# A change to a kernel

A Trainium2 kernel in raw Bass. Each change is traced through the code before it is run; then its result is given, and at the end why.

## The inputs

From the reference program:

~~~python
D_MODEL = 1024
BATCH = 1
SEQ = 256
DEPTH = 2
N_CONV_LAYERS = DEPTH // 2
N_ATTN_LAYERS = DEPTH - N_CONV_LAYERS
N_HEADS = 8
HEAD_DIM = D_MODEL // (2 * N_HEADS)
V_HEAD_DIM = 2 * HEAD_DIM
CONV_WIDTH = 31
FFN_CONV_WIDTH = 3
D_FF = ((8 * D_MODEL // 3 + 255) // 256) * 256
N_BUCKETS = 32
MAX_DISTANCE = 128
MAX_EXACT = N_BUCKETS // 2
Q_BLOCK = 128
EPS = 1e-6
N_MIXERS = 2
CHUNK = 64
RMS_EPS = 1e-6
RWKV_HEAD = 64
RWKV_HEADS = D_MODEL // RWKV_HEAD
DECAY_LORA = max(32, int(round(1.8 * D_MODEL ** 0.5 / 32)) * 32)
A_LORA = max(32, int(round(1.8 * D_MODEL ** 0.5 / 32)) * 32)
GATE_LORA = max(32, int(round(0.6 * D_MODEL ** 0.8 / 32)) * 32)
GN_EPS = 64e-5
N_SHIFT_MIX = 6
SGU_BLOCK = 128
D_SGU = D_MODEL
SGU_GROUPS = 8
SGU_GROUP_DIM = D_SGU // SGU_GROUPS
LN_EPS = 1e-5
D_FF_2 = -(-8 * D_MODEL // (3 * 256)) * 256
N_A = (DEPTH + 1) // N_MIXERS + (0 if N_MIXERS == 2 else 0)
N_B = DEPTH // N_MIXERS
_drawn_inputs = setup_inputs
def setup_inputs(seed=0):
    out = dict(first_inputs(seed))
    for name, value in second_inputs(seed + 1).items():
        if name != "x":
            out[name + "_2"] = value
    return out
def setup_inputs(seed=0):
    import zlib
    import numpy as np
    out = dict(_drawn_inputs(seed))
    spreads = {}
    factors = {'cm_b1': 2.966, 'rwkv_gn_b_2': 3.584, 'sgu_b_in_2': 4.847, 'sgu_ln_b_2': 8.0}
    for name, (base, spread) in spreads.items():
        noise = np.random.default_rng([zlib.crc32(name.encode()), seed]).standard_normal(out[name].shape)
        drawn = base * np.exp(spread * noise) if base else spread * noise
        out[name] = __import__('jax').numpy.asarray(drawn.astype(out[name].dtype))
    for name, factor in factors.items():
        out[name] = (out[name] * factor).astype(out[name].dtype)
    return out
~~~

## The kernel

This version passes the check below. Parts that the changes do not touch are left out, as marked.

~~~python
from contextlib import ExitStack
import math
import numpy as np
import concourse.bass as bass
from concourse import mybir
F32 = mybir.dt.float32
F32R = mybir.dt.float32r
ALU = mybir.AluOpType
ACT = mybir.ActivationFunctionType
AX_X = mybir.AxisListType.X
ds = bass.ds
P = 128
D = 1024
T = 256
DC = D // P
# ... lines 16 to 28 left out
RH = 16
# ... lines 30 to 84 left out
PARAMS = [
# ... lines 86 to 88 left out
    ("norm_g2", 64), ("mix", 48), ("w0", 8), ("a0", 8), ("k_k", 8), ("k_a", 8), ("r_k", 8),
# ... lines 90 to 145 left out
def program(nc, w8, w11, wmod, par, con, xin, relb, crow, lora_in, lora_out, sgu_ws, sgu_bs, out):
    scratch = nc.dram_tensor("rel_bias_rows", (HEADS, 384), F32, kind="Internal").ap()
    with ExitStack() as ctx:
        used = {}
        def S(name):
            if name not in used:
                used[name] = ctx.enter_context(nc.semaphore(name))
            return used[name]
# ... lines 154 to 248 left out
        K_ = at(6, "K_", [P, DC, T])
# ... lines 250 to 256 left out
        KK = at(13, "KK", [P, DC, T])
# ... lines 258 to 263 left out
        kk_tok, gn_root, gn_tok = inv[:, 1, 0:2 * RH], root[:, 0, 0:2 * RH], products[:, 0:2 * RH]
# ... lines 265 to 293 left out
        ps01, ps23, ps45 = (ctx.enter_context(nc.psum_tensor(n, [P, 1024], F32)) for n in ("ps01", "ps23", "ps45"))
        PS = [x[:, 512 * n:512 * (n + 1)] for x in (ps01, ps23, ps45) for n in range(2)]
# ... lines 296 to 299 left out
        def col(name, n=0):
            return par_sb[:, COL[name] + n:COL[name] + n + 1]
# ... lines 302 to 372 left out
        def wait(eng, sem, value):
            if isinstance(value, int) and value <= 0:
                return
            eng.wait_ge(sem, value)
# ... lines 377 to 409 left out
        def _(sp):
            sp.dma_start(cond[0:1], crow).then_inc(S("c_landed"), 16)
            def load_mod(m, s):
                wait(sp, mod_done, slot_free(m, s) if isinstance(m, int) else m)
# ... lines 414 to 418 left out
            def load_unit(name, i, r):
                kt = TILES[name]
                src = w8 if kt == KT else w11
                wait(sp, lo_made, START[name] - 3 + r + 4 * i)
# ... lines 423 to 498 left out
        def _(pe):
# ... lines 500 to 509 left out
            def to_waves(c):
                pe.wait_ge(S("dft_lo"), u_lo(c))
                wait(pe, S("spectrum_made"), c)
# ... lines 513 to 524 left out
            def from_waves(c):
                pe.wait_ge(S("dft_lo"), p_lo(c))
                wait(pe, S("cv_ready"), c)
# ... lines 528 to 544 left out
            def filter_waves():
# ... lines 546 to 554 left out
                for c in range(DC):
                    wait(pe, S("dft_hi"), c if c >= 2 else 0)
# ... lines 557 to 561 left out
            def two_units(name, oh, ol, fresh, after_chunk, beside):
                start = START[name]
                for r in range(2):
                    pe.wait_ge(lo_made, start + r + 1)
                    if not fresh:
                        wait(pe, evac_done, start + r - 3)
# ... lines 568 to 582 left out
            def layer(name, oh, ol, between=None, peel_first=False, fresh=False, after_chunk=None, beside=0, amid=None,
# ... lines 584 to 586 left out
                def body(i, last):
# ... lines 588 to 593 left out
                    for r in range(2 if both else 0, SLOTS):
# ... lines 595 to 598 left out
                        if not (fresh and isinstance(i, int) and i == 0):
                            wait(pe, evac_done, u - 3)
# ... lines 601 to 734 left out
            def scores(n):
# ... lines 736 to 739 left out
                wait(pe, S("att_exp"), 2 * n - 2)
# ... lines 741 to 748 left out
            def turn_probs(m):
                pe.wait_ge(S("att_probs"), m + 1)
                wait(pe, S("aT_copied"), m)
# ... lines 752 to 759 left out
            def weigh_values(m):
                pe.wait_ge(S("v_copied"), 2 * (m // 2) + 2)
                pe.wait_ge(S("aT_copied"), m + 1)
                wait(pe, S("o_copied"), m)
# ... lines 764 to 783 left out
            def attend(s):
                if s % 2 == 0 and s >= 6:
                    wait(pe, S("o_copied"), s - 3)
# ... lines 787 to 798 left out
            for u in range(DC):
# ... lines 800 to 802 left out
                wait(pe, S("v_copied"), 2 * u - 2)
# ... lines 804 to 842 left out
            spread_inverse(("x", 3), 1)
            keep_busy(3, 7)
            layer("ffn1_up", OH, OL, together=True)
            out_layer("ffn1_down", GH, GL, 3, 6)
            norm(4, 7)
            keep_busy(1, 7)
            spread_inverse(("x", 4), 1)
            keep_busy(12, 7)
            def half_sums(src, c, tb):
                return pe.matmul(PS[4][:, RH * tb + 2 * c:RH * tb + 2 * c + 2], src[:, tb * P:(tb + 1) * P], heads_ones[:, 0:P:RN],
                                 start=True, stop=True)
            def spread_halves(dst, by_token, c):
                for tb in range(2):
                    for b in range(2):
                        one = by_token[:, RH * tb + 2 * c + b:RH * tb + 2 * c + b + 1]
                        ins = pe.matmul(dst[RN * b:RN * (b + 1), tb * P:(tb + 1) * P], one.to_broadcast([P, RN]), ident,
                                        start=True, stop=True)
                return ins
            def kk_sum(c):
                pe.wait_ge(S("kksq_ready"), c + 1)
                half_sums((root, inv)[c % 2][:, 0], c, 0)
                half_sums((root, inv)[c % 2][:, 0], c, 1).then_inc(S("kk_summed"), 1)
            def kk_sums(i, r):
                if 4 * i + r >= 2:
                    kk_sum(4 * i + r - 2)
            layer("rw_k", OH, OL, kk_sums, beside=P, together=True)
            pe.wait_ge(S("late_landed"), 96)
            pe.wait_ge(evac_done, START["rw_k"] + 6)
            kk_sum(DC - 2)
            for k in range(DC):
                for j in range(2):
                    pe.wait_ge(S("xs_ready"), DC * j + k + 1)
                    ins = pe.matmul(PS[j][LORA * j:LORA * (j + 1), 0:T], l1[:, k, LORA * j:LORA * (j + 1)], xs[j][:, k],
                                    start=(k == 0), stop=(k == DC - 1))
                    if k == DC - 1:
                        ins.then_inc(S("lora1_done"), 1)
            kk_sum(DC - 1)
            pe.wait_ge(evac_done, START["rw_r"])
            def gate_first(chunks):
                for k in chunks:
                    pe.wait_ge(S("xs_ready"), 2 * DC + k + 1)
                    ins = pe.matmul(PS[2][:, 0:T], l1[:, k, 2 * LORA:2 * LORA + P], xs[2][:, k], start=(k == 0), stop=(k == DC - 1))
                    if k == DC - 1:
                        ins.then_inc(S("lora1_done"), 1)
            def gate_rest():
                for k in range(DC):
                    rows = slice(REST * (k % 4), REST * (k % 4 + 1))
                    ins = pe.matmul(PS[3][rows, 0:T], l1[:, k, 2 * LORA + P:2 * LORA + P + REST], xs[2][:, k],
                                    start=(k < 4), stop=(k >= 4))
                ins.then_inc(S("lora1_done"), 1)
            def second_factors(c):
                for b in range(2):
                    rows = slice(LORA * b, LORA * (b + 1))
                    if 2 <= c < DC - 1:
                        pe.wait_ge(S("lora2_used"), 2 * (c - 2) + b + 1)
                    elif c == DC - 1:
                        pe.wait_ge(S("lora1_used"), 3)
                    else:
                        pe.wait_ge(S("lora1_used"), b + 1)
                    pe.matmul(pair_banks(c)[b][:, 0:T], l2[rows, c * P:(c + 1) * P], root[rows, 0], start=True, stop=True
                              ).then_inc(S("lora2_done"), 1)
            pe.wait_ge(S("lora1_used"), 2)
            second_factors(0)
            second_factors(1)
            gate_first(range(0, 4))
            second_factors(2)
            second_factors(3)
            gate_first(range(4, DC))
            gate_rest()
            second_factors(4)
            second_factors(5)
            second_factors(6)
            second_factors(7)
            pe.wait_ge(S("lora1_used"), 4)
            pe.matmul(PS[3][:, T:2 * T], fold, rest_parts, start=True, stop=True).then_inc(S("lora1_done"), 1)
            pe.wait_ge(S("lora2_used"), 2 * 5 + 2)
            def kk_spreads(i, r):
                k = 4 * i + r
                if k == 0:
                    pe.wait_ge(S("lora2_used"), 2 * DC)
# ... lines 923 to 931 stand in the diff
                    for q in range(4):
                        for j in range(NB):
                            for tb, b in ((0, 2 * half_of + odd), (1, 2 * half_of + 1 - odd)):
                                rows, c, blk = rows_of(b), 4 * half_of + q, slice(BLK * j, BLK * (j + 1))
                                ins = pe.matmul(PS[4 + tb][blk, (4 * b + q) * BLK:(4 * b + q + 1) * BLK],
                                                Bt_[rows, c, tb * P + BLK * j:tb * P + BLK * (j + 1)],
                                                AR[rows, c, tb, 0, blk], start=True, stop=True)
                                if (q, j) == (3, NB - 1):
                                    ins.then_inc(S("dg_made"), 1)
            def decayed_products(tb, g):
                wait(pe, S("at_copied"), 4 * tb + g)
                for q in range(4):
                    for b in (g, g + 1):
                        c = 4 * (b // 2) + q
                        ins = pe.matmul(PS[6 + b % 2][:, q * P:(q + 1) * P], Bt_[rows_of(b), c, tb * P:(tb + 1) * P],
                                        AR[rows_of(b), c, tb, 0], start=True, stop=True)
                        if q == 3:
                            ins.then_inc(S("at_done"), 1)
            def receptance(i, r):
                kk_spreads(i, r)
                if 4 * i + r == 6:
                    pe.wait_ge(S("ara_made"), 2)
                    pe.wait_ge(S("bt_made"), 2)
                    diagonal_products(0)
            layer("rw_r", RH2, RL2, receptance, peel_first=True, peel_all=True)
            pe.wait_ge(S("ara_made"), 4)
            pe.wait_ge(S("bt_made"), 4)
            diagonal_products(1)
            def second_products(i, r):
                if 4 * i + r < 4:
                    decayed_products(*PAIRS[4 * i + r])
            layer("rw_v", OH, OL, second_products, peel_first=True)
            pe.wait_ge(evac_done, START["rw_out"])
            def rw_src(g, q):
                if g < 4:
                    return V_[:, 4 * (g % 2) + q, (g // 2) * P:(g // 2 + 1) * P]
                return (Bt_ if g < 6 else Kt_)[:, 4 * (g % 2) + q, 0:P]
            pe.wait_ge(S("kt_made"), 4)
            for g in range(8):
                wait(pe, S("rwt_copied"), g - 3)
                for q in range(4):
                    if g < 4:
                        ins = pe.matmul(PS[g % 4][:, q * P:(q + 1) * P], rw_src(g, q), centre, start=True, stop=True)
                    else:
                        ins = pe.transpose(PS[g % 4][:, q * P:(q + 1) * P], rw_src(g, q), ident)
                ins.then_inc(S("rwt_done"), 1)
            def gram(tb, g, qs, even_k, odd_k, even_b, odd_b):
                to = (g, even_k, even_b), (g + 1, odd_k, odd_b)
                for q in qs:
                    n = q - qs[0]
                    for b, pk, pb in to:
                        rows, tok, c = rows_of(b), slice(tb * P, (tb + 1) * P), 4 * (b // 2) + q
                        pe.matmul(PS[pk[n // 2]][:, (n % 2) * T:(n % 2 + 1) * T], Kt_[rows, c, tok],
                                  AR[rows, c, tb].rearrange("p a t -> p (a t)"), start=True, stop=True)
                    for b, pk, pb in to:
                        rows, tok, c = rows_of(b), slice(tb * P, (tb + 1) * P), 4 * (b // 2) + q
                        ins = pe.matmul(PS[pb][:, n * P:(n + 1) * P], Bt_[rows, c, tok], AR[rows, c, tb, 1],
                                        start=True, stop=True)
                        if q == qs[-1]:
                            ins.then_inc(S("gram_done"), 1)
            def half_gram(h):
                gram(0, 0, (2 * h, 2 * h + 1), (4,), (6,), 5, 7)
            def pair_gram(k):
                gram(*PAIRS[k], (0, 1, 2, 3), (0, 1), (4, 5), 2, 6)
            def first_x(tb):
                pe.wait_ge(S("tm_made"), 1)
                for n in range(RH * tb, RH * (tb + 1)):
                    for p, (a, m) in enumerate(HALVES):
                        ins = pe.matmul(PS[2 * tb + p][m:m + BLK, (n % RH) * BLK:(n % RH + 1) * BLK], AT[a:m, n, m:m + BLK],
                                        Tm[a:m, n, 0:BLK], start=True, stop=True)
                ins.then_inc(S("level_done"), 1)
            def first_t(tb):
                pe.wait_ge(S("tt_made"), 1)
                pe.wait_ge(S("level_by_act"), tb + 2)
                pe.wait_ge(S("level_by_dve"), tb + 1)
                for n in range(RH * tb, RH * (tb + 1)):
                    to = slice((n % RH) * BLK, (n % RH + 1) * BLK)
                    for p, (a, m) in enumerate(HALVES):
                        pe.matmul(PS[2 * tb + p][a:m, to], X32[m:m + BLK, n], TTd[m:m + BLK, n],
                                  start=True, stop=True)
# ... lines 1012 to 1163 left out
            for c in range(DC):
                wait(pe, S("gn_scaled"), c // 2 - 2)
                spread_halves(PS[5 + c // 2 % 3][:, c % 2 * T:(c % 2 + 1) * T], gn_tok, c).then_inc(S("gn_spread"), 1)
# ... lines 1167 to 1195 left out
            def spatial(g):
                wait(pe, S("sgu_used"), g - 3)
# ... lines 1198 to 1211 left out
        def _(act):
            def weights_hi(name, i, r, kt):
# ... lines 1214 to 1216 left out
                wait(act, mm_done, u - 3)
# ... lines 1218 to 1308 left out
            def conv_ffn_up(name, l):
                def evacuate(i, r, u):
# ... lines 1311 to 1315 left out
                    wait(act, S("prod_made"), pair - 1)
# ... lines 1317 to 1362 left out
            def conv_out(c):
                act.wait_ge(S("dft_summed"), SUMMED["from", c])
                act.activation(cv[:, c], PS[7][:, 0:T], ACT.Identity, bias=col("cm_dwb", c)).then_inc(S("cv_ready"), 1)
            def conv_up(i, r, u):
# ... lines 1367 to 1374 left out
                wait(act, evac_done, START["conv_up"] + 4 * i + r - 3)
# ... lines 1376 to 1396 left out
            for c in range(DC + 1):
                if c < DC:
                    act.wait_ge(S("cv_scaled"), c + 1)
                    act.activation(Y[:, c], cv[:, c], ACT.Silu, bias=col("cm_ln_b", c)).then_inc(S("cv_silu"), 1)
# ... lines 1401 to 1411 left out
            scaled_hi(2, lambda c: col("kv_norm_g", c))
# ... lines 1413 to 1438 left out
            def exponents(n):
# ... lines 1440 to 1442 left out
                wait(act, S("att_probs"), n - 1)
# ... lines 1444 to 1447 left out
            def turned_probs(m):
                nk = P * (m % 2 + 1)
                act.wait_ge(S("aT_done"), m + 1)
                wait(act, S("pv_done"), m - 3)
                act.activation(aT[:, m % 4, 0:nk], PS[6][:, (m % 2) * P:(m % 2) * P + nk], ACT.Copy).then_inc(S("aT_copied"), 1)
            def head_out(m):
# ... lines 1454 to 1457 left out
                if m % 2:
                    act.wait_ge(S("o_copied"), m + 1)
                    wait(act, S("ostat_done"), h - 1)
# ... lines 1461 to 1502 left out
            def keys_out(i, r, u):
                k = 4 * i + r
                act.wait_ge(mm_done, u + 1)
                wait(act, S("kk_summed"), k - 1)
                act.activation((root, inv)[k % 2][:, 0], PS[r][:, 0:T], ACT.Square, scale=col("k_k", k)
                               ).then_inc(S("kksq_ready"), 1)
                act.activation(K_[:, k], PS[r][:, 0:T], ACT.Copy).then_inc(evac_done, 1)
# ... lines 1510 to 1517 left out
            def second_out(c):
                for b, (dst, bias) in enumerate(((W_, "w0"), (A_, "a0"))):
                    act.wait_ge(S("lora2_done"), 2 * c + b + 1)
                    act.activation(dst[:, c], pair_banks(c)[b][:, 0:T], ACT.Sigmoid, bias=col(bias, c)
# ... lines 1522 to 1541 left out
            act.activation(kk_tok, PS[4][:, 0:2 * RH], ACT.Sqrt).then_inc(S("stage_root"), 1)
# ... lines 1543 to 1545 left out
            def decays(i, r, u):
# ... lines 1547 to 1556 left out
                if k in (5, 6):
                    act.wait_ge(S("abt_made"), 2 * (k - 4))
                    for c in range(4 * (k - 5), 4 * (k - 5) + 4):
                        act.activation(A_[:, c], A_[:, c], ACT.Identity, scale=col("k_a", c), bias=mid_ka[:, c:c + 1]
# ... lines 1561 to 1638 left out
            for c in range(4):
                act.activation(G2[:, c], G_[:, c], ACT.Copy, scale=col("gn_w", c)).then_inc(S("g_scaled"), 1)
            z_copy(2)
            for c in range(4, DC):
                act.activation(G2[:, c], G_[:, c], ACT.Copy, scale=col("gn_w", c)).then_inc(S("g_scaled"), 1)
# ... lines 1644 to 1668 left out
            scaled_hi(5, lambda c: col("norm_g2", 2 * DC + c))
# ... lines 1670 to 1673 left out
            scaled_hi(6, lambda c: col("norm_g2", 4 * DC + c))
            def gelu_out(dst, first, k):
                act.wait_ge(S("gelu_input"), first + k + 1)
                act.activation(dst[:, k], tmp[:, k % 4, 0], ACT.Gelu, bias=col("sgu_b_in", (DC if dst is Vs_ else 0) + k)
# ... lines 1678 to 1686 left out
            def gate_norm(i, r, u):
# ... lines 1688 to 1695 left out
                if k in (4, 5):
                    for c in range(4 * (k - 4), 4 * (k - 4) + 4):
                        act.wait_ge(S("v_scaled"), c + 1)
                        act.activation(Vs_[:, c], Vs_[:, c], ACT.Identity, bias=col("sgu_ln_b", c)).then_inc(S("vn_ready"), 1)
# ... lines 1700 to 1711 left out
            scaled_hi(7, lambda c: col("norm_g2", 6 * DC + c))
# ... lines 1713 to 1716 left out
        def _(dve):
            chain = Chain(dve, S("dve_chain"))
            stt = dve.scalar_tensor_tensor
# ... lines 1720 to 1725 left out
            def mod_unit(m, s, landed):
                dve.wait_ge(mod_landed[s], 16 * landed)
                stt(out=mod_at(m, s), in0=mod_at(m, s), scalar=1.0, in1=cond[:], op0=ALU.mult, op1=ALU.mult,
# ... lines 1729 to 1801 left out
            def scaled_lo(c, gain):
                oh_count[0] += 1
                dve.wait_ge(S("oh_ready"), oh_count[0])
                stt(out=OL[:, c], in0=X[:, c], scalar=gain(c), in1=OH[:, c].bitcast(F32), op0=ALU.mult, op1=ALU.subtract
# ... lines 1806 to 1810 left out
            def low_part(src, h, l, c, shift=None):
# ... lines 1812 to 1815 left out
                else:
                    ins = stt(out=l[:, c], in0=src[:, c], scalar=mods[:, shift + c:shift + c + 1],
                              in1=h[:, c].bitcast(F32), op0=ALU.add, op1=ALU.subtract)
                ins.then_inc(operand_ready, 1)
            def norm(n, uses):
                token_inverse(1, S("xroot_ready"), n + 1)
                wait_spread(("x", n))
                for gain, h, l, shift in uses:
                    for c in range(DC + 2):
                        if c < DC:
                            stt(out=HT[:, c], in0=X[:, c], scalar=gain(c), in1=spread(1), op0=ALU.mult, op1=ALU.mult
# ... lines 1827 to 1829 left out
            def par_gain(name, n):
                return lambda c: col(name, n + c)
# ... lines 1832 to 1837 left out
            def scale_gain(n, which):
                l, k = divmod(n, 2)
                chain.link(stt(out=ngain[:, n], in0=mods[:, 48 * l + 8 + 24 * k:48 * l + 16 + 24 * k], scalar=1.0,
# ... lines 1841 to 1865 left out
            def first_norm(c):
                stt(out=HT[:, c], in0=X[:, c], scalar=ngain[:, 0, c:c + 1], in1=inv[:, 1], op0=ALU.mult, op1=ALU.mult
# ... lines 1868 to 1874 left out
            chain.link(dve.tensor_tensor(small[:, 2:3], col("lam", 0), col("lam", 1), ALU.mult))
            chain.link(dve.tensor_tensor(small[:, 3:4], col("lam", 2), col("lam", 3), ALU.mult))
# ... lines 1877 to 1900 left out
            def conv_up(i, r, u):
# ... lines 1902 to 1909 left out
                stt(out=gated[:, c % 2], in0=PS[r - 1][:, 0:T], scalar=col("cm_b1", c), in1=tmp[:, 0, r // 2],
# ... lines 1911 to 1931 left out
            for c in range(DC):
                stt(out=cv[:, c], in0=PS[1][:, 0:T], scalar=-1 / D, in1=cv[:, c], op0=ALU.mult, op1=ALU.add
# ... lines 1934 to 1936 left out
            for c in range(DC):
                stt(out=cv[:, c], in0=cv[:, c], scalar=col("cm_ln_g", c), in1=inv[:, 0], op0=ALU.mult, op1=ALU.mult
# ... lines 1939 to 1955 left out
            def product(q, pair, a, b):
                dve.wait_ge(S("silu_made"), pair + 1)
                wait(dve, S("hidden_split"), pair - 1)
                dve.tensor_tensor(tmp[:, 3, q], a, b, ALU.mult).then_inc(S("prod_made"), 1)
            def conv_ffn_up(name, l):
                units0 = 2 * FC * l
                def evacuate(i, r, u):
# ... lines 1963 to 1967 left out
                    stt(out=t[:, 1:], in0=PS[r][:, 0:T - 1], scalar=par_sb[:, ds(w + 2 * FC, 1)], in1=t[:, 1:],
                        op0=ALU.mult, op1=ALU.add).then_inc(S("tap1_made"), 1)
                    dve.wait_ge(S("tap1_made"), unit + 1)
                    stt(out=t[:, 2:], in0=PS[r][:, 0:T - 2], scalar=par_sb[:, ds(w, 1)], in1=t[:, 2:],
# ... lines 1972 to 2003 left out
            def query_input(c):
                stt(out=HT[:, c], in0=X[:, c], scalar=ngain[:, 2, c:c + 1], in1=inv[:, 1], op0=ALU.mult, op1=ALU.mult
# ... lines 2006 to 2020 left out
            def bias_rest(half):
                four = slice(HEADS // 2 * half, HEADS // 2 * (half + 1))
                dve.wait_ge(S("bias_hi"), 2)
                stt(out=bias_lo[:, four], in0=biasrev[:, four, ::-1], scalar=-1.0, in1=bias[:, four].bitcast(F32),
                    op0=ALU.mult, op1=ALU.subtract).then_inc(S("att_scaled"), 1)
            def beside_queries(i, r, u):
# ... lines 2027 to 2033 left out
                if k == 5:
                    chain.link(dve.tensor_scalar(small[:, 0:1], col("subln_g"), 1.0 - LAMBDA_INIT, None, ALU.mult))
# ... lines 2036 to 2039 left out
            def value_out(c):
                dve.wait_ge(mm_done, START["att_v"] + c + 1)
                wait(dve, S("v_turned"), c - 1)
# ... lines 2043 to 2048 left out
            def lowest(n):
                s, nk = n % 2, P * (n % 2 + 1)
                wait(dve, S("att_exp"), 2 * n - 2)
# ... lines 2052 to 2055 left out
            def probabilities(m):
# ... lines 2057 to 2059 left out
                wait(dve, S("aT_done"), m - 1)
                chain.link(dve.tensor_scalar(aa[:, s, 0:nk], pr[:, s, 1, 0:nk], rs[:, 2 * s + 1:2 * s + 2], neg_lam,
                                             ALU.mult, ALU.mult))
                stt(out=aa[:, s, 0:nk], in0=pr[:, s, 0, 0:nk], scalar=rs[:, 2 * s:2 * s + 1], in1=aa[:, s, 0:nk],
# ... lines 2064 to 2083 left out
            for c in range(DC + 2):
                if c == 4:
                    head_inverse(FIRST_HEADS, HEADS, S("stage_root"), 3)
                if c < DC:
                    dve.wait_ge(S("o_spread"), c + 1)
                    stt(out=O[:, c], in0=O[:, c], scalar=small[:, 0:1], in1=PS[SPREAD_BANK[c]][:, 0:T], op0=ALU.mult, op1=ALU.mult
# ... lines 2090 to 2100 left out
            scale_gain(3, 6 * DC)
            norm(3, [(own_gain(ngain, 3), OH, OL, 48 + 24)])
            conv_ffn_up("ffn1_up", 1)
            next_modulation("ffn1_up")
            gate_gain(3, 7 * DC)
            chain.add(dve.tensor_reduce(fold.rearrange("p (a i) -> p a i", i=REST),
                              ident.rearrange("p (j i) -> p i j", i=REST).unsqueeze(1).to_broadcast([P, 4, REST, 4]), AX_X, ALU.add))
            layer("ffn1_down")
            residual(3)
            early_weight("ffn1_down")
            token_inverse(1, S("xroot_ready"), 5)
            chain.add(dve.memset(H[:, :, 0:1], 0.0))
            def mixed(dst, j, c, sem):
                stt(out=dst, in0=XX[:, c], scalar=col("mix", DC * j + c), in1=H[:, c, 1:], op0=ALU.mult, op1=ALU.add
                    ).then_inc(sem, 1)
            def mixed_xt(j, n, c):
                wait(dve, operand_ready, ready_at["rw_k"] + DC * n + c - 3)
                mixed(xt[:, c % 4], j, c, S("xt_ready"))
            def mixed_lo(n, h, l, c):
                dve.wait_ge(S("xh_ready"), DC * n + c + 1)
                dve.tensor_tensor(l[:, c], xt[:, c % 4], h[:, c].bitcast(F32), ALU.subtract).then_inc(operand_ready, 1)
            wait_spread(("x", 4))
            for p in range(DC // 2 + 1):
                c = 2 * p
                if c < DC:
                    for k in (c, c + 1):
                        stt(out=H[:, k, 1:], in0=X[:, k], scalar=col("norm_g2", k), in1=spread(1), op0=ALU.mult, op1=ALU.mult
                            ).then_inc(S("ht_ready"), 1)
                    if p == 0:
                        chain.sync()
                    dve.wait_ge(S("ht_ready"), 4 * DC + c + 2)
                    dve.tensor_tensor(XX[:, c:c + 2], H[:, c:c + 2, 0:T], H[:, c:c + 2, 1:], ALU.subtract
                                      ).then_inc(S("xx_ready"), 1)
                    dve.wait_ge(S("xx_ready"), p + 1)
                    for k in (c, c + 1):
                        mixed_xt(1, 0, k)
                if p:
                    for k in (c - 2, c - 1):
                        mixed_lo(0, OH, OL, k)
            def low_rank_inputs(i, r, u):
                k = 4 * i + r
                if k < 4:
                    for c in range(4 * (k % 2), 4 * (k % 2) + 4):
                        mixed(xs[k // 2][:, c], 3 + k // 2, c, S("xs_ready"))
                else:
                    p = 2 * (k - 4)
                    for c in (p, p + 1):
                        mixed_xt(0, 1, c)
                    if p:
                        for c in (p - 2, p - 1):
                            mixed_lo(1, RH2, RL2, c)
            layer("rw_k", low_rank_inputs, peel_all=True, made=1)
            for c in range(DC):
                mixed(xs[2][:, c], 5, c, S("xs_ready"))
                if c < 2:
                    mixed_lo(1, RH2, RL2, DC - 2 + c)
            dve.wait_ge(mm_done, START["rw_r"])
            for c in range(DC + 2):
                if c < DC:
                    mixed_xt(2, 2, c)
                if c >= 2:
                    mixed_lo(2, OH, OL, c - 2)
            chain.add(dve.memset(cum[:, :, 0:1], 0.0))
            chain.add(dve.tensor_scalar(mid_ka[:], cols("k_a", 0, DC), -1.0, 1.0, ALU.mult, ALU.add))
            for j in range(2 * DC):
                if j % 2 == 0:
                    dve.wait_ge(S("lora2_used"), j + 1)
                chain.add(dve.tensor_tensor_scan(cum[:, j, 1:P + 1], ones, W_[:, j // 2, (j % 2) * P:(j % 2 + 1) * P], 0.0,
                                                 ALU.mult, ALU.add))
            dve.wait_ge(S("stage_root"), 4)
            chain.link(dve.tensor_scalar(kk_tok, kk_tok, 1e-12, None, ALU.max))
            dve.reciprocal(kk_tok, kk_tok).then_inc(S("kkinv_ready"), 1)
            weights_lo("rw_r", 0, 0, KT)
            chain.sync()
            chain.link(dve.tensor_copy(mid[:, 0], cum[:, :, P // 2]))
            for g in range(4):
                js = slice(4 * g, 4 * g + 4)
                dve.tensor_tensor(cum[:, js], cum[:, js], mid[:, 0, js].unsqueeze(2).to_broadcast([P, 4, P + 1]), ALU.subtract
                                  ).then_inc(S("cum_ready"), 1)
            chain.add(stt(out=centre, in0=heads_ones, scalar=-1 / RN, in1=ident, op0=ALU.mult, op1=ALU.add))
            def flat_blocks(x, p):
# ... lines 2182 to 2188 stand in the diff
                dve.wait_ge(S("e1_ready"), p + 1)
                stt(out=AR[:, 2 * p:2 * p + 2, :, 0], in0=KK[:, 2 * p:2 * p + 2].rearrange("p c (b t) -> p c b t", b=2),
                    scalar=-1.0, in1=E1[:, 4 * p:4 * p + 4, 0:P].rearrange("p (c b) t -> p c b t", b=2),
                    op0=ALU.mult, op1=ALU.mult).then_inc(S("ara_made"), 1)
            def removal_out(p):
                dve.wait_ge(S("kk_ready"), 2 * p + 2)
                dve.tensor_tensor(Bt_[:, 2 * p:2 * p + 2], KK[:, 2 * p:2 * p + 2], A_[:, 2 * p:2 * p + 2], ALU.mult
                                  ).then_inc(S("abt_made"), 1)
            def removal_decayed(p):
                dve.wait_ge(S("abt_made"), p + 1)
                dve.wait_ge(S("e2_ready"), p + 1)
                dve.tensor_tensor(flat_blocks(Bt_, p), flat_blocks(Bt_, p), E2[:, 4 * p:4 * p + 4, 1:P + 1], ALU.mult
# ... lines 2201 to 2209 stand in the diff
                if k == 3:
                    removal_out(1)
                    removal_in(1)
                    removal_decayed(0)
                if k == 4:
                    removal_out(2)
                    removal_out(3)
                    removal_decayed(1)
                if k == 5:
                    for p in (2, 3):
                        removal_in(p)
                        removal_decayed(p)
                if k >= 6:
                    dve.wait_ge(S("key_scale"), 4 * (k - 5))
                    for p in (2 * k - 12, 2 * k - 11):
                        two = slice(2 * p, 2 * p + 2)
                        dve.tensor_tensor(K_[:, two], K_[:, two], A_[:, two], ALU.mult).then_inc(S("k_scaled"), 1)
            layer("rw_r", key_parts, peel_all=True, made=1)
            def solve_steps(first, end):
                for s in range(first, end):
                    k, m = s + 1, BLK - 1 - s
                    t = products[:, 0:m * k].rearrange("p (t c) -> p t c", c=k)
                    chain.link(dve.tensor_tensor(t, Ld[:, k:, s].unsqueeze(2).to_broadcast([P, m, k]),
                                                 U[:, s, 0:k].unsqueeze(1).to_broadcast([P, m, k]), ALU.mult))
                    chain.link(dve.tensor_tensor(U[:, k:, 0:k], U[:, k:, 0:k], t, ALU.add))
            STEPS = [0, 12, 14, 16, 18, 20, 22, 25, 28]
            def substitution(i, r, u):
                k = 4 * i + r
                if k == 0:
                    dve.wait_ge(S("dg_made"), 8)
                    chain.link(dve.transpose(Ld[:], ps45[:, :].rearrange("p (m t) -> p t m", t=BLK)))
                    dve.sem_inc(S("ld_made"), 1)
                    dve.wait_ge(S("u_started"), 2)
                solve_steps(STEPS[k], STEPS[k + 1])
                p = k % 4
                if k < 4:
                    dve.wait_ge(S("k_scaled"), p + 1)
                    dve.tensor_tensor(flat_blocks(Kt_, p), flat_blocks(K_, p), E2[:, 4 * p:4 * p + 4, 1:P + 1], ALU.mult
                                      ).then_inc(S("kt_made"), 1)
                else:
                    dve.wait_ge(evac_done, START["rw_v"])
                    dve.tensor_tensor(AR[:, 2 * p:2 * p + 2, :, 1], R_[:, 2 * p:2 * p + 2].rearrange("p c (b t) -> p c b t", b=2),
                                      E1[:, 4 * p:4 * p + 4, 1:P + 1].rearrange("p (c b) t -> p c b t", b=2), ALU.mult
                                      ).then_inc(S("arr_made"), 1)
                if k == 7:
                    chain.link(dve.tensor_tensor(dec[:], E1[:, 0::2, P], E2[:, 1::2, 0], ALU.mult))
            layer("rw_v", substitution, peel_all=True, hold=True)
            solve_steps(STEPS[8], BLK - 1)
            def blocks_of(bank, rows, width):
                return bank[rows, :].rearrange("p (n w) -> p n w", w=width)
            both = con_sb[:, CCOL["before"]:CCOL["before"] + 2 * P].unsqueeze(1).to_broadcast([P, 2, 2 * P])
            def over_heads(m):
                return m.unsqueeze(1).to_broadcast([P, 4, P])
            def gram_masks(k, b):
                dve.wait_ge(S("gram_done"), 2 * k + b % 2 + 3)
                wait(dve, S("yc_done"), k - 1)
                first = 4 * (b % 2)
                for g in range(2):
                    chain.add(dve.tensor_tensor(apk[k % 2][:, b % 2, 2 * g:2 * g + 2],
                                                PS[first + g][:, :].rearrange("p (q t) -> p q t", q=2), both, ALU.mult))
                dve.tensor_tensor(apb[k % 2][:, b % 2], PS[first + 2][:, :].rearrange("p (q t) -> p q t", q=4),
                                  over_heads(const("upto")), ALU.mult).then_inc(S("apb_made"), 1)
            def half_masks(h):
                for b in range(2):
                    dve.wait_ge(S("gram_done"), 2 * h + b + 1)
                    two = slice(2 * h, 2 * h + 2)
                    chain.add(dve.tensor_tensor(apk[0][:, b, two], PS[4 + 2 * b][:, :].rearrange("p (q t) -> p q t", q=2),
                                                both, ALU.mult))
                    dve.tensor_tensor(apb[0][:, b, two], PS[5 + 2 * b][:, 0:T].rearrange("p (q t) -> p q t", q=2),
                                      const("upto").unsqueeze(1).to_broadcast([P, 2, P]), ALU.mult).then_inc(S("apb_made"), 1)
            def state_out(k):
                tb, g = PAIRS[k]
                dve.wait_ge(S("state_done"), k + 1)
                dve.wait_ge(S("zeros_made"), 5)
                for b in (g, g + 1):
                    rows, first = rows_of(b), head(b, 0)
                    dve.tensor_tensor(SZ[rows, first:first + 7:2], PS[3 if k % 2 else 7][rows, 0:4 * RN].rearrange("p (q i) -> p q i", q=4),
                                      dec[rows, 4 * (b // 2):4 * (b // 2) + 4].unsqueeze(2).to_broadcast([RN, 4, RN]),
                                      ALU.mult).then_inc(S("state_made"), 1)
            dve.wait_ge(S("kt_made"), 4)
# ... lines 2290 to 2325 left out
            for c in range(DC):
                stt(out=BON[:, c], in0=R_[:, c], scalar=col("r_k", c), in1=K_[:, c], op0=ALU.mult, op1=ALU.mult
# ... lines 2328 to 2337 left out
            for c in range(DC):
                dve.wait_ge(S("bon_by_v"), c // 2 + 1)
                chain.add(stt(out=BON[:, c], in0=BON[:, c], scalar=col("gn_b", c), in1=G_[:, c], op0=ALU.add, op1=ALU.mult))
# ... lines 2341 to 2391 left out
            def gate_norm(i, r, u):
                k = 4 * i + r
                gelu_input(k, START["sgu_u"])
                if k == 1:
                    dve.wait_ge(S("channel_sum"), 2)
                    for c in range(DC):
                        stt(out=Vs_[:, c], in0=PS[7][:, 0:T], scalar=-1 / D, in1=Vs_[:, c], op0=ALU.mult, op1=ALU.add
# ... lines 2399 to 2403 left out
                if k in (4, 5):
                    for c in range(4 * (k - 4), 4 * (k - 4) + 4):
                        stt(out=Vs_[:, c], in0=Vs_[:, c], scalar=col("sgu_ln_w", c), in1=spread(0), op0=ALU.mult, op1=ALU.mult
# ... lines 2407 to 2427 left out
        def _(pool):
            def add_up(n):
                for c in range(1, DC - 1):
                    pool.wait_ge(S("ysq_ready"), DC * n + c + 1)
                    wait(pool, S("sq_added"), (DC - 2) * (n - 1) + c - 1)
# ... lines 2433 to 2453 left out
            pool.wait_ge(S("kk_ready"), DC)
# ... lines 2455 to 2483 left out
def kernel(**inputs):
# ... lines 2485 to 2505 left out
    given = {
# ... lines 2507 to 2512 left out
        "k_k": _columns(a["rwkv_k_k_2"]), "k_a": _columns(a["rwkv_k_a_2"]), "r_k": _columns(a["rwkv_r_k_2"]),
# ... lines 2514 to 2542 left out
~~~

## The check

Each version is built for the chip and then run in the instruction-level simulator with its race detector on. The run must end, and the outputs must be finite and agree with the reference within bounds. A version can fail by a data race, a semaphore race, a deadlock, NaN or inf, wrong values, a read of memory that it has not written, or a refusal by the build. The simulator fills memory that was never written with NaN and refuses most reads of bytes that still belong to an earlier tile. The race detector takes semaphore waits and drains, with what follows from them, as order. Queue order serves between TensorE's matmuls and transposes, except in the row-tile case below; on another engine it does not order a compute instruction's write after an earlier compute instruction's read, whatever the distance. It also counts as data races, when nothing orders them, two engines on one PSUM bank and 32-partition quadrant, reads included; two matmuls from different row tiles of one tiling mode into one bank and quadrant; and two Pool instructions in which different Q7 cores both read or both write the same 16 partitions, the cores being counted from each operand's start partition. A wait on an engine's compute instruction covers its earlier compute instructions. Most reads of SBUF or PSUM bytes last written under another tensor's name are refused, padding included.

## Change 1, to the kernel above

~~~diff
--- before.py
+++ after.py
@@ -923,9 +923,9 @@
                     pe.wait_ge(S("lora1_used"), 5)
                 if k == 1:
                     pe.wait_ge(S("kkinv_ready"), 1)
-                for c in range(max(3 * k - 3, 0), min(3 * k, DC)):
-                    wait(pe, S("kk_ready"), c - 2)
-                    spread_halves(PS[5 + c % 3][:, 0:T], kk_tok, c).then_inc(S("kk_spread"), 1)
+                for c in {1: range(0, 6), 2: range(6, DC)}.get(k, ()):
+                    wait(pe, S("kk_ready"), c - 5)
+                    spread_halves(PS[5 + c % 3][:, T * (c // 3 % 2):T * (c // 3 % 2 + 1)], kk_tok, c).then_inc(S("kk_spread"), 1)
             def diagonal_products(half_of):
                 for odd in range(2):
                     wait(pe, S("dg_made"), 4 * half_of + 2 * odd)
@@ -2182,7 +2182,8 @@
                 return x[:, 2 * p:2 * p + 2].rearrange("p c (b t) -> p (c b) t", b=2)
             def key_direction(c):
                 dve.wait_ge(S("kk_spread"), c + 1)
-                stt(out=KK[:, c], in0=K_[:, c], scalar=col("k_k", c), in1=PS[5 + c % 3][:, 0:T], op0=ALU.mult, op1=ALU.mult
+                stt(out=KK[:, c], in0=K_[:, c], scalar=col("k_k", c),
+                    in1=PS[5 + c % 3][:, T * (c // 3 % 2):T * (c // 3 % 2 + 1)], op0=ALU.mult, op1=ALU.mult
                     ).then_inc(S("kk_ready"), 1)
             def removal_in(p):
                 dve.wait_ge(S("kk_ready"), 2 * p + 2)
@@ -2201,9 +2202,8 @@
                                   ).then_inc(S("bt_made"), 1)
             def key_parts(i, r, u):
                 k = 4 * i + r
-                if k < 3:
-                    for c in range(3 * k, min(3 * k + 3, DC)):
-                        key_direction(c)
+                for c in {0: range(0, 6), 1: range(6, DC)}.get(k, ()):
+                    key_direction(c)
                 if k == 2:
                     removal_out(0)
                     removal_in(0)
~~~

### Trace

1. The hunks, in the diff's order.
 - PE, `kk_spreads`: the chunks issued per slot go from 3, 3, 2 (at k = 1, 2, 3) to 6, 2 (at k = 1, 2). The guard goes from `kk_ready >= c - 2` to `kk_ready >= c - 5`. The target goes from `PS[5 + c % 3][:, 0:T]` to a half of that bank picked by `c // 3 % 2`.
 - DVE, `key_direction`: `in1` now reads the matching half of `PS[5 + c % 3]`. The wait `kk_spread >= c + 1` and the `kk_ready` increment are unchanged.
 - DVE, `key_parts`: the `key_direction` calls go from 3, 3, 2 at k = 0, 1, 2 to 6, 2 at k = 0, 1.

2. Addresses. T = 256 and each `PS[n]` has 512 fp32 columns, which is one 2 KiB bank per partition. The mapping is:
 - c = 0: bank 5, columns 0:256. c = 1: bank 6, 0:256. c = 2: bank 7, 0:256.
 - c = 3: bank 5, 256:512. c = 4: bank 6, 256:512. c = 5: bank 7, 256:512.
 - c = 6: bank 5, 0:256. c = 7: bank 6, 0:256.
 
 Every slice stays within 512 columns, and the reader uses the same expression as the writer. Is any byte overwritten too early? The only reuse is c = 6 over c = 0 and c = 7 over c = 1. Their guards are `kk_ready >= 1` and `kk_ready >= 2`, which are exactly the reads of c = 0 and c = 1. By bytes the ring of six is sound.

3. Semaphore counts. `kk_spread` still gets one increment per c, 8 in all, from PE in order c = 0..7. `spread_halves` returns its last matmul (tb = 1, b = 1), and the increment sits on that. `kk_ready` still gets 8 increments from DVE in the same order. No new increment or clear appears, so no wait gains a second source.

4. Could the regrouping deadlock? On DVE, `key_parts` at k = 0 now needs `kk_spread >= 6`, and PE issues those six at k = 1. The earlier code needed 3 at k = 0, also issued by PE at k = 1, so the lag in slots is the same. At k = 1 DVE needs 8, issued by PE at k = 2; earlier it needed 6 from the same slot. PE at k = 1 first needs `kkinv_ready >= 1`, which DVE raises by `dve.reciprocal(kk_tok, kk_tok)` before the layer begins. PE at k = 1 has only nonpositive guards (c - 5 from -5 to 0), and `wait` returns at once for those. PE at k = 2 needs `kk_ready` 1 and 2, which DVE gives during its k = 0. No cycle appears in the printed lines; the interior of `layer` is left out.

5. Matmul legality and PSUM bits. Each matmul has `start=True, stop=True` and nothing accumulates. The Trainium skill's PSUM page says that a first matmul clears written-bits over the bank, but not data, so writing columns 256:512 leaves the values in 0:256 in place. The operands are `kk_tok` broadcast and `ident`, with the full 128 contraction rows, so the row tile does not change; only column tiles differ, through b. The DVE instruction has one PSUM tensor input, `in1`, with `K_` in SBUF. These operands are legal.

6. Is sharing of a bank between two engines closed? The pairing is now finer than a bank, while the guard counts bytes. The PSUM page says that collisions go by bank and 32-partition quadrant, reads against writes included, and that disjoint columns do not help. The check counts exactly that as a data race. So each pair on the same bank needs an order.

7. Run PE slot k = 1 by hand, after `kkinv_ready`:
 - c = 0: no guard, four matmuls into bank 5 columns 0:256 over all partitions (rows 0:64 and 64:128), then `kk_spread` = 1.
 - c = 1: bank 6, `kk_spread` = 2. c = 2: bank 7, `kk_spread` = 3.
 - c = 3: `wait(pe, S("kk_ready"), -2)` emits nothing; four matmuls into bank 5 columns 256:512, all four quadrants, `kk_spread` = 4.
 
 DVE slot k = 0: `key_direction(0)` does `dve.wait_ge(S("kk_spread"), 1)` and then reads bank 5 columns 0:256 on all 128 partitions.

8. What orders the DVE read of c = 0 against the PE write of c = 3? In one direction, the read would have to wait for `kk_spread >= 4`, but it waits for 1. In the other, PE would have to wait for `kk_ready >= 1` before c = 3. In the old lines `wait(pe, S("kk_ready"), c - 2)` gave exactly that at c = 3, and the new guard removed it. The loop body between c = 0 and c = 3 holds no other wait. `evac_done` and `lo_made` waits belong to the unit bodies, outside this loop. The suspicion stands: two engines touch bank 5, all quadrants, with nothing between them.

9. The same at the other chunks. c = 4 writes bank 6 against the read of c = 1, and c = 5 writes bank 7 against the read of c = 2; their guards are -1 and 0, so nothing is emitted. At slot k = 2, c = 6 writes bank 5 after `kk_ready >= 1`, while the read of c = 3 in bank 5 is `kk_ready` number 4, so that pair is also open. c = 7 in bank 6 waits for 2, while the read of c = 4 makes 5.

10. Could the DVE be kept from starting c = 0 until all six spreads are done? `key_parts` k = 0 runs `for c in range(0, 6): key_direction(c)`, and each call carries its own `c + 1` wait. The first read is released at count 1. Nothing printed before it asks for more of `kk_spread`.

11. Contrast in the same kernel: the group-norm spreads also put two chunks in one bank, `PS[5 + c // 2 % 3]`, with guard `gn_scaled` at `c // 2 - 2`, which counts whole banks. Its consumer is left out, so no more is taken from it.

12. Later users of bank 5: `diagonal_products(0)` at k = 6 writes `PS[4 + tb]` after `ara_made >= 2`. `removal_in(1)` raises that at DVE k = 3, after all eight `key_direction` calls on the same engine. A wait on an engine's compute instruction covers its earlier compute instructions, so the last reads are ordered.

13. Weighing. Values, counts and progress hold; the bank conflict of steps 7 to 9 lacks any ordering on every schedule, and it comes first at bank 5 with c = 3 against c = 0. The forecast is that the race detector reports a PSUM bank conflict between a TensorE write and the VectorE read.

Verdict before the run: it fails with a data race (chance of passing: 4 in 100).

### Result

The version failed with a data race.

~~~text
PsumBankConflict: PSUM bank conflict (core 0): DVE READ(ps45) and the earlier PE WRITE(ps45) both use PSUM bank 5, partitions 0-31, and nothing orders them: the earlier instruction is PE instruction #5450 and engine DVE is only synchronized with PE instructions through #5439.
Prior Instruction I-5166 :  PE Matmult out=[dt.float32@ps45_set+896:[[1024, 64], [1, 128]]] in=[dt.float32@con_sb_55_set:[[1456, 128], [1, 128]], dt.float32@inv_57_set+278:[[512, 128], [0, 64]]] start_tensor_calc=True stop_tensor_calc=True tile_size=(128, 64) tile_position=(0, 0) 
Current Instruction I-12815 : DVE TensorScalarPtr wait:S[kk_spread]>=1 out=[dt.float32@KK_132_set:[[2048, 128], [1, 256]]] in=[dt.float32@K__125_set:[[2048, 128], [1, 256]], dt.float32@par_sb_54_set+949:[[1021, 128], [1, 1]], dt.float32@ps45_set+512:[[1024, 128], [1, 256]]] op0=AluOpType.mult reverse0=False op1=AluOpType.mult reverse1=False apply_transpose=False is_tensor_scalar_addr=False is_scalar_tensor_tensor=True is_tensor_tensor_scan=False negate_second_output=False  update:S[kk_ready]++1
~~~

## Trying a fix

Step 8 found it: `ps45_set+896` and `inv_57_set+278` are c = 3, tb = 1, b = 0; the read `kk_spread>=1` covers PE only to #5439, not #5450. Step 9's pairs share it. Paired writes must precede both reads; c = 6, 7 must follow reads 4, 5.

~~~diff
--- before.py
+++ after.py
@@ -925,5 +925,5 @@
                     pe.wait_ge(S("kkinv_ready"), 1)
                 for c in {1: range(0, 6), 2: range(6, DC)}.get(k, ()):
-                    wait(pe, S("kk_ready"), c - 5)
+                    wait(pe, S("kk_ready"), c - 2 if c >= 6 else 0)
                     spread_halves(PS[5 + c % 3][:, T * (c // 3 % 2):T * (c // 3 % 2 + 1)], kk_tok, c).then_inc(S("kk_spread"), 1)
             def diagonal_products(half_of):
@@ -2182,5 +2182,5 @@
                 return x[:, 2 * p:2 * p + 2].rearrange("p c (b t) -> p (c b) t", b=2)
             def key_direction(c):
-                dve.wait_ge(S("kk_spread"), c + 1)
+                dve.wait_ge(S("kk_spread"), c + 4 if c < 3 else c + 1)
                 stt(out=KK[:, c], in0=K_[:, c], scalar=col("k_k", c),
                     in1=PS[5 + c % 3][:, T * (c // 3 % 2):T * (c // 3 % 2 + 1)], op0=ALU.mult, op1=ALU.mult
~~~

Reads 0 to 2 now wait for counts 4 to 6, after both writes of their bank; writes 6 and 7 wait for reads 4 and 5. The six spreads need no read, and the six reads need only PE slot 1, so no cycle shows. The remaining risk is that KK chunks 3 to 7 are written a slot earlier, over memory whose former users stand in left-out lines. A pass is likely. Chance of passing: 88 in 100.

The patched version passed the check.

The run confirms that the two changed waits order every bank pair that the check looks for, with groups of six and two and the half-bank targets kept; the patched version was not run on a chip. It cures the fault. Where the text before the run says that writes 6 and 7 wait for reads 4 and 5, it means the fourth and fifth reads, those of chunks 3 and 4. Each read of chunks 0 to 2 now waits for the three spreads after its own; the read of chunk 0 may still run beside the writes of chunks 4 and 5. Neither hunk was tested alone. By the printed lines, the old guard `c - 2` on every chunk, with the reader's wait left at `c + 1`, would also order each pair, but the spread of chunk 3 would again wait for the read of chunk 0; that was not run.

## Why change 1 failed

The rule comes from the check: two engines on one PSUM bank and 32-partition quadrant need an order, whatever the columns. Before the change, three chunks took three banks, and `c - 2` held each later write until the last read of its bank.

A chip can be harmed: the Trainium skill's PSUM page reports error 1004 and wrong data for a TensorE write overlapping a VectorE read, disjoint columns included. This overlap on a chip was not run.

The trace in hindsight. The forecast was right, by the reported cause. Steps 7 and 8 decided it, and they hold.

Step 9's other pairs recount correctly: chunks 4 and 5 have guards -1 and 0; chunk 6 waits for 1 where the read of chunk 3 makes 4, and chunk 7 waits for 2 where 5 is needed. The message stops at the first pair. For chunks 6 and 7 the counts alone do not settle that the pairs were open, as step 9 says: slots k = 1 and k = 2 are separate calls, and the body of `layer`, whose waits such as `lo_made` may stand between them, is partly left out. The patched version orders every one of these pairs by `kk_spread` or `kk_ready`.

Step 4 left the interior of `layer` open; the patched version, with stronger waits in the same slots, shows that the regrouping does not deadlock. Its pass also answers the forecast's worry over `KK` chunks 3 to 7, which the change writes a slot earlier: the check found no fault there. Step 11 rested partly on left-out lines and carried no weight.

To carry over. When a change packs two chunks into the halves of one PSUM bank, recount every wait per bank rather than per column range, so that each half's write is ordered against the other half's read. In the repair the reader waits for both halves to be written, and the next writer for both to be read.
